# Two hybrid-attention layers, then a state-space and attention mixer with mixture-of-experts

A Trainium2 kernel in Tile, and a series of changes to it. Each change is traced through the code, then its result is given.

Each of the two layers runs `attention` and then `ffn`, with activations held as [128, 512] tiles split into a high and a low fp32r part, so that three TensorE matmuls in `mm3` stand for one fp32 product. `attention` runs three latent-head passes, spills projected heads to the DRAM tiles `hld` and `vd`, reloads them for two chunk passes and three differential passes, and projects all outputs back onto the residual in DRAM. Softmax takes scores from PSUM with VectorE and ScalarE, and `pv` transposes the probabilities and accumulates both heads of a pass in the single `o` bank. All tiles come from tagged pools: in SBUF and PSUM a tile takes a slot at its first write, keeps it until its last access, and later tiles of the tag queue behind it in code order. The framework derives semaphore waits from these accesses, for SBUF, PSUM and the DRAM tiles alike.

## The inputs

The reference program's inputs, by name, type and shape:

~~~text
x: float32 [1, 512, 1024]
positions: int32 [1, 512]
attn_norm: float32 [2, 1024]
w_in: float32 [2, 1024, 2336]
mla_q_norm: float32 [2, 256]
mla_w_uq: float32 [2, 256, 576]
mla_kv_norm: float32 [2, 128]
mla_w_ukv: float32 [2, 128, 768]
diff_lambda: float32 [2, 4, 32]
diff_norm: float32 [2, 384]
chunk_rel_bias: float32 [2, 4, 320]
mla_out_norm: float32 [2, 384]
chunk_out_norm: float32 [2, 256]
w_out: float32 [2, 1024, 1024]
ffn_norm: float32 [2, 1024]
w_ffn_in: float32 [2, 1024, 5632]
ffn_conv_w: float32 [2, 3, 5632]
ffn_conv_b: float32 [2, 5632]
w_ffn_out: float32 [2, 2816, 1024]
final_norm: float32 [1024]
norm_mix_g_2: float32 [1, 1024]
w_in_2: float32 [1, 1024, 4104]
b_forget_2: float32 [1, 8]
q_norm_g_2: float32 [1, 64]
k_norm_g_2: float32 [1, 64]
ssm_A_re_2: float32 [1, 32, 64]
ssm_A_im_2: float32 [1, 32, 64]
ssm_log_dt_2: float32 [1, 32]
ssm_B_re_2: float32 [1, 32, 64, 16]
ssm_B_im_2: float32 [1, 32, 64, 16]
ssm_C_re_2: float32 [1, 32, 16, 64]
ssm_C_im_2: float32 [1, 32, 16, 64]
ssm_D_2: float32 [1, 512]
w_glu_2: float32 [1, 512, 512]
w_proj_attn_2: float32 [1, 512, 1024]
w_proj_ssm_2: float32 [1, 512, 1024]
w_out_2: float32 [1, 1024, 1024]
norm_ffn_g_2: float32 [1, 1024]
w_router_group_2: float32 [1, 1024, 4]
b_router_group_2: float32 [1, 4]
w_router_expert_2: float32 [1, 1024, 32]
b_router_expert_2: float32 [1, 32]
w_expert_gate_2: float32 [1, 32, 1024, 256]
w_expert_up_2: float32 [1, 32, 1024, 256]
w_expert_down_2: float32 [1, 32, 256, 1024]
~~~

## The kernel

This version passes the check below. Parts that the changes do not touch are left out, as marked.

~~~python
import math
from contextlib import ExitStack
import numpy as np
import concourse.bass as bass
import concourse.tile as tile
from concourse import mybir
F32 = mybir.dt.float32
F32R = mybir.dt.float32r
BF16 = mybir.dt.bfloat16
I32 = mybir.dt.int32
AF = mybir.ActivationFunctionType
OP = mybir.AluOpType
AX = mybir.AxisListType
PSUM = bass.MemoryType.PSUM
DRAM = bass.MemoryType.DRAM
S = 512
D = 1024
KD = 8
EPS = 1e-6
NEG = -1e30
LAYERS = 2
DFF = 2816
KF = DFF // 128
QOFF = [0, 128, 384, 768]
QW = 1280
ROPE_INV = [
# ... lines 27 to 32 left out
_C = {}
_o = 0
for _n, _w in (("ident", 128), ("ones", 128), ("mchunk", 128), ("mcausal", 128), ("half", 2),
               ("inv", 1), ("sgn", 1), (None, 0),
               ("hsgn", 1), ("hneg", 1), ("iota", 64), ("npow", 16), ("dmask", 128)):
    if _n is None:
        NCST = _o
# ... lines 40 to 42 left out
NALL = _o
NSLOT = 512
NHB = 20
def _constants():
    c = np.zeros((128, NALL), np.float32)
    i = np.arange(128)
    def put(name, a):
        o, w = _C[name]
        c[:, o:o + w] = a
# ... lines 52 to 70 left out
_M = {}
# ... lines 72 to 75 left out
NMC = _o
def _moe_constants():
    c = np.zeros((128, NMC), np.float32)
    i = np.arange(128)
    def put(name, a):
        o, w = _M[name]
        c[:, o:o + w] = a
    put("ltri", i[:, None] < i[None, :])
    put("i4", np.arange(4))
    put("i8", np.arange(8))
    put("i32", np.arange(32))
    put("thr", np.repeat(np.arange(1, 4), 32) * 128.0 + 0.5)
    put("te", np.tile(np.arange(32), 3))
    put("tj", np.repeat(np.arange(1, 4), 32))
    put("pn", i[:, None] + 1)
    rows = np.zeros((128, 4, 2, 4), np.int32)
    t = 128 * np.arange(4)[None, :] + i[:, None]
# ... lines 93 to 97 left out
def _mtiles(w, cols):
    k = w.shape[0] // 128
    n = len(cols) // 128
    a = w[:, np.asarray(cols)]
    return np.ascontiguousarray(a.reshape(k, 128, n, 128).transpose(2, 1, 0, 3)).reshape(n, 128, k * 128)
def _cols(v):
    return np.ascontiguousarray(v.reshape(-1, 128).T)
SP1 = {"attn": 0, "mq": 8, "mkv": 10, "diff": 11, "mout": 14, "cout": 17, "ffn": 19, "cw": 27, "cb": 27 + 132}
NSP1 = 27 + 132 + 44
SP2 = {"fin": 0, "mix": 8, "ffn": 16, "qg": 24, "kg": 25, "bf": 26}
NSP2 = 27
def _host(inp):
    f = {k: np.asarray(v) for k, v in inp.items()}
    a = {"cst": _constants()}
    a["xT"] = np.ascontiguousarray(f["x"][0].T).reshape(KD, 128, S)
    a["pos"] = f["positions"].astype(np.int32).reshape(1, S)
    r = np.arange
# ... lines 115 to 167 left out
    a["sp2"] = np.concatenate([
        _cols(f["final_norm"]), _cols(f["norm_mix_g_2"][0]), _cols(f["norm_ffn_g_2"][0]),
        np.tile(f["q_norm_g_2"][0], 2)[:, None], np.tile(f["k_norm_g_2"][0], 2)[:, None], bf], 1)
    def two(x, y):
        return np.concatenate([x, y], 0)
# ... lines 173 to 177 left out
    a["mcst"], a["mrow"] = _moe_constants()
    wr = np.concatenate([f["w_router_group_2"][0], f["w_router_expert_2"][0], np.zeros((D, 92), np.float32)], 1)
    a["wr"] = _mtiles(wr, r(128))
    a["br"] = np.concatenate([f["b_router_group_2"][0], f["b_router_expert_2"][0]]).reshape(1, 36)
    a["gffn"] = f["norm_ffn_g_2"].reshape(1, D)
    gu = np.concatenate([f["w_expert_gate_2"][0], f["w_expert_up_2"][0]], 2).reshape(32, 2, 4, 128, 512)
    dn = f["w_expert_down_2"][0].reshape(32, 1, 2, 128, 1024)
    a["we"] = np.concatenate([gu.transpose(0, 1, 3, 2, 4).reshape(32, 2, 128, 2048),
                              dn.transpose(0, 1, 3, 2, 4).reshape(32, 1, 128, 2048)], 1)
    a["ssdt"] = f["ssm_log_dt_2"].reshape(1, 32)
    a["ssd"] = f["ssm_D_2"].reshape(1, 512)
    return a
BUFS = {"xs": 4, "sqa": 1, "PT": 8, "xh": 4, "xl": 4, "ud": 4, "fd": 1, "xrd": 1, "tab": 1, "yb": 1, "ld": 1, "Bd": 1, "hld": 10, "vd": 5}
class K:
    def __init__(self, tc, A, out, stop=None, dbg=None):
        self.tc, self.nc, self.A, self.out = tc, tc.nc, A, out
        self.stop, self.dbg = stop, dbg
        self.n = 0
    def T(self, pool, shape, dt, tag):
        self.n += 1
        return pool.tile(shape, dt, tag=tag, name=f"{tag}_{self.n}", bufs=BUFS.get(tag))
    def run(self):
        nc, tc = self.nc, self.tc
        with ExitStack() as c:
            e = c.enter_context
            self.cp = e(tc.tile_pool(name="cp", bufs=1))
            self.dr = e(tc.tile_pool(name="dr", bufs=2, space=DRAM))
            self.pacc = e(tc.tile_pool(name="pacc", bufs=3, space=PSUM))
            self.ps = e(tc.tile_pool(name="ps", bufs=2, space=PSUM))
            self.pt = e(tc.tile_pool(name="pt", bufs=2, space=PSUM))
            self.po = e(tc.tile_pool(name="po", bufs=1, space=PSUM))
            self.smp = e(tc.tile_pool(name="smp", bufs=6))
            self.late = ExitStack()
            with ExitStack() as c2:
                e = c2.enter_context
                self.wfp = e(tc.tile_pool(name="wfp", bufs=3))
                self.wsp = e(tc.tile_pool(name="wsp", bufs=2))
                self.xp = e(tc.tile_pool(name="xp", bufs=2))
                self.rp = e(tc.tile_pool(name="rp", bufs=1))
                self.hb = e(tc.tile_pool(name="hb", bufs=NHB))
                self.spp = e(tc.tile_pool(name="spp", bufs=2))
                self.vp = e(tc.tile_pool(name="vp", bufs=1))
# ... lines 220 to 225 left out
    def psum(self, pool, tag, shape=(128, 512)):
        return self.T(pool, list(shape), F32, tag)
    def split(self, hi, lo, src, scale=None):
        nc = self.nc
        if scale is None:
            nc.scalar.activation(hi, src, AF.Copy)
            nc.vector.tensor_tensor(lo, src, hi.bitcast(F32), op=OP.subtract)
        else:
            nc.scalar.activation(hi, src, AF.Copy, scale=scale)
            nc.vector.scalar_tensor_tensor(lo, src, scale, hi.bitcast(F32), op0=OP.mult, op1=OP.subtract)
    def mm3(self, out, lh, rh, start, stop):
        mm = self.nc.tensor.matmul
        mm(out, lh[0], rh[0], start=start, stop=False)
        mm(out, lh[0], rh[1], start=False, stop=False)
        self.last_mm = mm(out, lh[1], rh[0], start=False, stop=stop).ins
    def weights(self, src):
        nc = self.nc
        n = src.shape[-1]
        w = self.T(self.wfp, [128, 1024], F32, "w")[:, :n]
        nc.sync.dma_start(w, src)
        hi = self.T(self.wsp, [128, 1024], F32R, "wh")[:, :n]
        lo = self.T(self.wsp, [128, 1024], F32R, "wl")[:, :n]
        self.split(hi, lo, w)
        return hi, lo
    def proj(self, w, o, h, acc, first=True, last=True):
        n = len(h)
        for k in range(n):
            c = slice(o + 128 * k, o + 128 * k + 128)
            self.mm3(acc, (w[0][:, c], w[1][:, c]), h[k], first and k == 0, last and k == n - 1)
    def newton(self, v, n):
# ... lines 256 to 266 left out
        return y
    def tok_sums(self, sqs, rhs, n):
        pt = self.psum(self.pt, "t")
        for t in range(4):
            for i, sq in enumerate(sqs):
                self.nc.tensor.matmul(pt[:, n * t:n * t + n], sq[:, 128 * t:128 * t + 128], rhs,
                                      start=i == 0, stop=i == len(sqs) - 1)
        return pt[:, :4 * n]
    def rstd(self, sqs, width, scale=None):
        nc = self.nc
        pt = self.tok_sums(sqs, self.c("ones")[:, 0:1], 1)
        v = self.T(self.smp, [128, 8], F32, "nv")[:, :4]
        nc.vector.tensor_scalar(v, pt, 1.0 / width, EPS, op0=OP.mult, op1=OP.add)
        y = self.newton(v, 4)
        if scale is not None:
            y2 = self.T(self.smp, [128, 8], F32, "ny")[:, :4]
            nc.vector.tensor_scalar(y2, y, scale, None, op0=OP.mult)
            y = y2
        return y
    def bcast(self, y):
        pt = self.psum(self.pt, "t")
        for t in range(4):
            self.nc.tensor.matmul(pt[:, 128 * t:128 * t + 128], y[:, t:t + 1].to_broadcast([128, 128]),
                                  self.c("ident"), start=True, stop=True)
        return pt
    def bcast_sb(self, y, tag="R"):
        pt = self.bcast(y)
        r = self.T(self.rp, [128, 512], F32, tag)
        self.nc.scalar.copy(r, pt)
        return r
    def c(self, name):
        o, w = _C[name]
        if o >= NCST:
            return self.cst2[:, o - NCST:o - NCST + w]
        return self.cst[:, o:o + w]
# ... lines 302 to 316 left out
    def tables(self):
        nc, A, cp = self.nc, self.A, self.cp
        with self.tc.tile_pool(name="st", bufs=1) as st:
            pi = self.T(st, [128, 512], I32, "pi")
            nc.gpsimd.dma_start(pi, A["pos"].to_broadcast([128, 512]))
            pf = self.T(st, [128, 512], F32, "pf")
            nc.vector.tensor_copy(pf, pi)
            qi = self.T(st, [128, 4], I32, "qi")
            nc.gpsimd.dma_start(qi, A["pos"].rearrange("a (t p) -> p (a t)", p=128))
            posq = self.T(st, [128, 4], F32, "posq")
            nc.vector.tensor_copy(posq, qi)
            nc.vector.tensor_scalar(posq, posq, -1.0, None, op0=OP.mult)
            R = slice(64, 128)
            ang = self.T(st, [128, 512], F32, "ang")
            nc.vector.tensor_scalar(ang[R], pf[R], self.c("inv")[R], None, op0=OP.mult)
            kk = self.T(st, [128, 512], F32, "kk")
            nc.vector.tensor_scalar(kk[R], ang[R], 1.0 / (2 * math.pi), 12582912.0, op0=OP.mult, op1=OP.add)
            nc.vector.tensor_scalar(kk[R], kk[R], 12582912.0, None, op0=OP.subtract)
            self.reduce_2pi(ang[R], kk[R])
            q = slice(64, 96)
            nc.scalar.activation(ang[q], ang[q], AF.Abs)
            nc.vector.tensor_scalar(ang[q], ang[q], -1.0, math.pi / 2, op0=OP.mult, op1=OP.add)
            nc.vector.tensor_scalar(ang[R], ang[R], math.pi, -math.pi, op0=OP.min, op1=OP.max)
            nc.scalar.activation(self.CS[R], ang[R], AF.Sin, scale=self.c("sgn")[R])
            dist = self.T(st, [128, QW], F32, "dist")
            for t in range(4):
                n = 128 * (t + 1)
                nc.scalar.activation(dist[:, QOFF[t]:QOFF[t] + n], pf[:, :n], AF.Abs, bias=posq[:, t:t + 1])
            for h in range(6):
                B = self.T(st, [128, QW], F32, f"B{h % 2}")
                nc.vector.tensor_scalar(B, dist, -(2.0 ** (-8.0 * (h + 1) / 6)) * 32.0 ** 0.5, None, op0=OP.mult)
                nc.gpsimd.dma_start(self.Bd[h], B)
            z = self.T(st, [128, 256], F32, "z")
            nc.gpsimd.memset(z, 0.0)
            self.vt = []
            self.vi = 0
            for i in range(2):
                t = []
                for a in "hl":
                    v = self.T(self.vp, [128, 4, 192], F32R, f"v{a}{i}")
                    nc.vector.tensor_copy(v[:, :, 64:128], z.rearrange("p (a b) -> p a b", a=4))
                    t.append(v)
                self.vt.append(t)
    def reduce_2pi(self, x, k):
        nc = self.nc
        rest = 2 * math.pi
        for bits in (2, 9, 17, None):
            if bits is None:
                p = float(np.float32(rest))
            else:
                p = math.floor(rest * 2.0 ** bits) / 2.0 ** bits
                rest -= p
            nc.vector.scalar_tensor_tensor(x, k, -p, x, op0=OP.mult, op1=OP.add)
    def x_in(self):
        nc, A = self.nc, self.A
        self.xd = [A["xT"][m] for m in range(KD)]
        self.hn = []
        for m in range(KD):
            x = self.T(self.xp, [128, 512], F32, "xs")
            nc.sync.dma_start(x, self.xd[m])
            self.h_tile(x, m, self.sp[:, SP1["attn"] + m:SP1["attn"] + m + 1])
    def h_tile(self, x, m, gain):
        nc = self.nc
        if m == 0:
            self.sqacc = self.T(self.xp, [128, 512], F32, "sqa")
            nc.scalar.activation(self.sqacc, x, AF.Square)
        else:
            sq = self.T(self.xp, [128, 512], F32, "sq")
            nc.scalar.activation(sq, x, AF.Square)
            nc.vector.tensor_tensor(self.sqacc, self.sqacc, sq, op=OP.add)
        hi = self.T(self.hb, [128, 512], F32R, "hb")
        lo = self.T(self.hb, [128, 512], F32R, "hb")
        self.split(hi, lo, x, scale=gain)
        self.hn.append((hi, lo))
    def x_new(self, x, m, gain, xd):
        self.nc.sync.dma_start(xd, x)
        self.h_tile(x, m, gain)
    def xdram(self):
        d = self.T(self.dr, [KD, 128, 512], F32, "xd")
        return [d[m] for m in range(KD)]
    def pv(self, E, vt, hd, o):
        nc = self.nc
        groups = [[(0, 0)], [(1, 0), (3, 384)], [(2, 0)]]
        PT = {}
        for g in groups:
            bank = self.psum(self.pt, "t")
            w = 0
            for kt, off in g:
                for qt in range(kt, 4):
                    c = off + 128 * (qt - kt)
                    nc.tensor.transpose(bank[:, c:c + 128], E[:, QOFF[qt] + 128 * kt:QOFF[qt] + 128 * kt + 128], self.c("ident"))
                    w = max(w, c + 128)
            hi = self.T(self.ap, [128, 512], F32R, "PT")
            lo = self.T(self.ap, [128, 512], F32R, "PT")
            self.split(hi[:, :w], lo[:, :w], bank[:, :w])
            for kt, off in g:
                n = 512 - 128 * kt
                PT[kt] = (hi[:, off:off + n], lo[:, off:off + n])
        vh, vl = vt
        s = slice(64 * hd, 64 * hd + 128)
        for i, kt in enumerate((0, 1, 3, 2)):
            self.mm3(o[:, 128 * kt:512], (vh[:, kt, s], vl[:, kt, s]), PT[kt],
                     hd == 0 and i == 0, hd == 1 and i == 3)
    def vtile(self, src, parts):
        nc = self.nc
        i = self.vi
        self.vi = (i + 1) % len(self.vt)
        hi, lo = self.vt[i]
        bank = self.psum(self.pt, "t")
        bv = bank.rearrange("p (k b c) -> p k b c", k=4, b=2)
        ident = self.c("ident")
        for b, (a, p) in enumerate(zip(src, parts)):
            for k in range(4):
                n = p.stop - p.start
                if n == 128:
                    nc.tensor.transpose(bank[:, 128 * k:128 * k + 128], a[:, 128 * k:128 * k + 128], ident)
                else:
                    nc.tensor.transpose(bv[:, k, b, :], a[p, 128 * k:128 * k + 128], ident[p, p])
        dh = hi.rearrange("p k (b c) -> p k b c", b=3)[:, :, 0:3:2, :]
        dl = lo.rearrange("p k (b c) -> p k b c", b=3)[:, :, 0:3:2, :]
        self.split(dh, dl, bv)
        return hi, lo
    def softmax(self, score, bias=None, scale=1.0, mask=None):
        nc = self.nc
        E = self.T(self.ap, [128, QW], F32, "E")
        sm = self.T(self.smp, [128, 4], F32, "sm")
        for qt in range(4):
            n = 128 * (qt + 1)
            sp = self.psum(self.ps, "s")
            score(qt, sp[:, :n])
            nc.tensor.matmul(sp[:, n - 128:n], self.identb, mask, start=False, stop=True)
            e = E[:, QOFF[qt]:QOFF[qt] + n]
            mx = self.T(self.smp, [128, 1], F32, "mx")
            if bias is None:
                nc.vector.reduce_max(mx, sp[:, :n], axis=AX.X, negate=True)
                nc.scalar.activation(e, sp[:, :n], AF.Exp, bias=mx, accum_out=sm[:, qt:qt + 1])
            else:
                nc.vector.tensor_tensor_reduce(out=e, in0=sp[:, :n], in1=bias(qt, n), scale=-scale, scalar=3.0e38,
                                               op0=OP.add, op1=OP.min, accum_out=mx)
                nc.scalar.activation(e, e, AF.Exp, bias=mx, scale=-1.0, accum_out=sm[:, qt:qt + 1])
        r = self.T(self.smp, [128, 4], F32, "rs")
        nc.vector.reciprocal(r, sm)
        return E, r
    def normalise(self, E, r, eng):
        nc = self.nc
        for qt in range(4):
            e = E[:, QOFF[qt]:QOFF[qt] + 128 * (qt + 1)]
            if eng == "v":
                nc.vector.tensor_scalar(e, e, r[:, qt:qt + 1], None, op0=OP.mult)
            else:
                nc.scalar.activation(e, e, AF.Copy, scale=r[:, qt:qt + 1])
    def layer(self, l):
        tc = self.tc
        if l == 0:
            self.tables()
        with ExitStack() as c:
            e = c.enter_context
            self.ap = e(tc.tile_pool(name=f"ap{l}", bufs=6))
            self.qkp = e(tc.tile_pool(name=f"qk{l}", bufs=18))
            self.tfp = e(tc.tile_pool(name=f"tf{l}", bufs=6))
            self.attention(l)
        with ExitStack() as c:
            e = c.enter_context
            self.hp = e(tc.tile_pool(name=f"hid{l}", bufs=40))
            self.fp = e(tc.tile_pool(name=f"ffn{l}", bufs=3))
            self.ffn(l)
    def attention(self, l):
        nc, tc, A, sp = self.nc, self.tc, self.A, self.sp
        h = self.hn
        wsrc = A["wp"][l]
        HB = lambda dt=F32R: self.T(self.hb, [128, 512], dt, "hb")
        TF = lambda dt=F32: self.T(self.tfp, [128, 512], dt, "tf")
        QK = lambda: self.T(self.qkp, [128, 512], F32R, "qk")
        y = self.rstd([self.sqacc], D)
        R = self.bcast_sb(y)
        lamt = TF()[:, :128]
        nc.gpsimd.dma_start(lamt, A["lam"][l].to_broadcast([128, 128]))
        lv = lamt.rearrange("p (a b c) -> p a b c", a=2, b=2)
        lp = self.T(self.smp, [128, 2, 32], F32, "lp")
        nc.vector.tensor_tensor(lp, lv[:, :, 0, :], lv[:, :, 1, :], op=OP.mult)
        ls = self.T(self.smp, [128, 2], F32, "ls")
        nc.vector.reduce_sum(ls, lp, axis=AX.X)
        le = self.T(self.smp, [128, 2], F32, "le")
        nc.scalar.activation(le, ls, AF.Exp)
        lam = self.T(self.smp, [128, 1], F32, "lam")
        lam_init = 0.8 - 0.6 * math.exp(-0.3 * l)
        nc.vector.tensor_tensor(lam, le[:, 0:1], le[:, 1:2], op=OP.subtract)
        nc.vector.tensor_scalar(lam, lam, lam_init, None, op0=OP.add)
        def gain(name, i):
            return sp[:, SP1[name] + i:SP1[name] + i + 1]
        def mtile(i):
            w = self.weights(wsrc[i])
            acc = self.psum(self.pacc, "acc")
            self.proj(w, 0, h, acc)
            return acc
        def latent(ids, name, width, scale=None):
            hl, sqs = [], []
            for j, i in enumerate(ids):
                acc = mtile(i)
                raw = TF()
                nc.vector.tensor_tensor(raw, acc, R, op=OP.mult)
                sq = self.T(self.xp, [128, 512], F32, "sq")
                nc.scalar.activation(sq, raw, AF.Square)
                sqs.append(sq)
                a, b = QK(), QK()
                self.split(a, b, raw, scale=gain(name, j))
                hl.append((a, b))
            return hl, self.rstd(sqs, width, scale)
        cq, rq = latent((0, 1), "mq", 256, 96.0 ** -0.5)
        ckv, rkv = latent((2,), "mkv", 128)
        pt = self.bcast(rq)
        RQ = self.T(self.rp, [128, 512], F32, "RQ")
        nc.scalar.copy(RQ[0:64], pt[0:64])
        nc.vector.tensor_tensor(RQ[64:128], pt[64:128], self.CS[64:128], op=OP.mult)
        Rkv = self.bcast_sb(rkv, "Rkv")
        acc = mtile(3)
        kt = TF()
        U = slice(64, 128)
        nc.vector.tensor_tensor(kt[U], acc[U], R[U], op=OP.mult)
        nc.vector.tensor_tensor(kt[U], kt[U], self.CS[U], op=OP.mult)
        kr = TF()
        nc.vector.tensor_tensor(kr[64:96], kt[64:96], kt[96:128], op=OP.add)
        nc.vector.tensor_copy(kr[96:128], kr[64:96])
        krh, krl = QK(), QK()
        self.split(krh[U], krl[U], kr[U])
        o_tiles = []
        for p in range(3):
            w = self.weights(A["wu"][l, p])
            qs, ks, vs = [], [], []
            for hd in range(2):
                acc = self.psum(self.pacc, "acc")
                self.proj(w, 256 * hd, cq, acc)
                t = TF()
                nc.vector.tensor_tensor(t, acc, RQ, op=OP.mult)
                q = (QK(), QK())
                self.split(q[0], q[1], t)
                qs.append(q)
                acc = self.psum(self.pacc, "acc")
                self.proj(w, 512 + 128 * hd, ckv, acc)
                t = TF()
                nc.vector.tensor_tensor(t, acc, Rkv, op=OP.mult)
                k = (QK(), QK())
                self.split(k[0][0:64], k[1][0:64], t[0:64])
                for i, s in enumerate((krh, krl)):
                    nc.sync.dma_start(k[i][U].bitcast(F32), s[U].bitcast(F32))
                ks.append(k)
                vs.append(t)
            vt = self.vtile(vs, (U, U))
            o = self.psum(self.po, "o")
            for hd in range(2):
                def score(qt, out, q=qs[hd], k=ks[hd]):
                    c = slice(128 * qt, 128 * qt + 128)
                    n = 128 * (qt + 1)
                    nc.tensor.matmul(out, q[0][:, c], k[0][:, :n], start=True, stop=False)
                    nc.tensor.matmul(out, q[0][:, c], k[1][:, :n], start=False, stop=False)
                    nc.tensor.matmul(out, q[1][:, c], k[0][:, :n], start=False, stop=False)
                E, r = self.softmax(score, mask=self.mchunk)
                self.normalise(E, r, "s")
                self.pv(E, vt, hd, o)
            ot = HB(F32)
            nc.vector.tensor_copy(ot, o)
            o_tiles.append(ot)
        def norm_out(tiles, name, width):
            sqs = []
            for i, t in enumerate(tiles):
                sq = self.T(self.xp, [128, 512], F32, "sq")
                nc.scalar.activation(sq, t, AF.Square)
                if i == 0:
                    sqs = sq
                else:
                    nc.vector.tensor_tensor(sqs, sqs, sq, op=OP.add)
            rr = self.bcast_sb(self.rstd([sqs], width), "Ro")
            res = []
            for i, t in enumerate(tiles):
                nc.vector.scalar_tensor_tensor(t, t, gain(name, i), rr, op0=OP.mult, op1=OP.mult)
                a, b = HB(), HB()
                self.split(a, b, t)
                res.append((a, b))
            return res
        o_all = norm_out(o_tiles, "mout", 384)
        def spill(i):
            acc = mtile(i)
            t = TF()
            nc.vector.tensor_tensor(t, acc, R, op=OP.mult)
            hl = TF(F32R), TF(F32R)
            self.split(hl[0], hl[1], t)
            d = self.T(self.dr, [2, 128, 512], F32, "hld")
            for j in range(2):
                nc.sync.dma_start(d[j], hl[j].bitcast(F32))
            return d
        def spill_v(i):
            acc = mtile(i)
            t = TF()
            nc.vector.tensor_tensor(t, acc, R, op=OP.mult)
            d = self.T(self.dr, [128, 512], F32, "vd")
            nc.sync.dma_start(d, t)
            return d
        def values(d):
            vf = TF()
            nc.sync.dma_start(vf, d)
            return self.vtile([vf], [slice(0, 128)])
        chunk = [(spill(13 + 3 * p), spill(14 + 3 * p), spill_v(15 + 3 * p)) for p in range(2)]
        diff = [(spill(4 + 3 * p), spill(5 + 3 * p), spill_v(6 + 3 * p)) for p in range(3)]
        o_tiles = []
        for p in range(2):
            dq, dk, dv = chunk[p]
            vt = values(dv)
            o = self.psum(self.po, "o")
            for hd in range(2):
                rows = slice(64 * hd, 64 * hd + 64)
                q, k0, k1 = QK(), QK(), QK()
                for g in range(2):
                    gr = slice(64 * g, 64 * g + 64)
                    nc.sync.dma_start(q[gr].bitcast(F32), dq[g, rows, :])
                    nc.sync.dma_start(k0[gr].bitcast(F32), dk[0, rows, :])
                    nc.sync.dma_start(k1[gr].bitcast(F32), dk[1, rows, :])
                TB = TF()
                nc.sync.dma_start(TB, A["tb"][l, 2 * p + hd])
                nc.scalar.activation(TB, TB, AF.Copy, scale=8.0)
                def score(qt, out, q=q, k0=k0, k1=k1):
                    c = slice(128 * qt, 128 * qt + 128)
                    n = 128 * (qt + 1)
                    nc.tensor.matmul(out, q[:, c], k0[:, :n], start=True, stop=False)
                    nc.tensor.matmul(out, q[:, c], k1[:, :n], start=False, stop=False)
                E, r = self.softmax(score, bias=lambda qt, n: TB[:, 384 - 128 * qt:512], scale=0.125, mask=self.mchunk)
                self.normalise(E, r, "s")
                self.pv(E, vt, hd, o)
            ot = HB(F32)
            nc.vector.tensor_copy(ot, o)
            o_tiles.append(ot)
        o_all += norm_out(o_tiles, "cout", 256)
        scale_d = 32.0 ** -0.5
        for p in range(3):
            stacks = []
            for s in range(2):
                d = diff[p][s]
                tiles = []
                for i in range(4):
                    t = QK()
                    for g in range(4):
                        part = g // 2 if s == 0 else g % 2
                        nc.sync.dma_start(t[32 * g:32 * g + 32].bitcast(F32), d[part, 32 * i:32 * i + 32, :])
                    tiles.append(t)
                stacks.append(tiles)
            vt = values(diff[p][2])
            o = self.psum(self.po, "o")
            for hd in range(2):
                B = self.T(self.ap, [128, QW], F32, "E")
                nc.sync.dma_start(B, self.Bd[2 * p + hd])
                es = []
                for m in range(2):
                    def score(qt, out, q=stacks[0][2 * hd + m], k=stacks[1][2 * hd + m]):
                        nc.tensor.matmul(out, q[:, 128 * qt:128 * qt + 128], k[:, :128 * (qt + 1)], start=True, stop=False)
                    es.append(self.softmax(score, bias=lambda qt, n: B[:, QOFF[qt]:QOFF[qt] + n], scale=scale_d, mask=self.mchunk))
                (E0, r0), (E1, r1) = es
                rl = self.T(self.smp, [128, 4], F32, "rs")
                nc.vector.tensor_scalar(rl, r1, lam, None, op0=OP.mult)
                self.normalise(E1, rl, "s")
                for qt in range(4):
                    c = slice(QOFF[qt], QOFF[qt] + 128 * (qt + 1))
                    nc.vector.scalar_tensor_tensor(E0[:, c], E0[:, c], r0[:, qt:qt + 1], E1[:, c], op0=OP.mult, op1=OP.subtract)
                self.pv(E0, vt, hd, o)
            ot = TF()
            nc.vector.tensor_copy(ot, o)
            sq = self.T(self.xp, [128, 512], F32, "sq")
            nc.scalar.activation(sq, ot, AF.Square)
            pt = self.tok_sums([sq], self.c("half"), 2)
            v = self.T(self.smp, [128, 8], F32, "nv")
            nc.vector.tensor_scalar(v, pt, 1.0 / 64, EPS, op0=OP.mult, op1=OP.add)
            yy = self.newton(v, 8)
            rep = self.T(self.tfp, [128, 8, 64], F32, "tf")
            nc.scalar.activation(rep, yy.unsqueeze(2).to_broadcast([128, 8, 64]), AF.Copy, scale=1.0 - lam_init)
            pt = self.psum(self.pt, "t")
            rf = rep.rearrange("p a b -> p (a b)")
            for t in range(4):
                nc.tensor.matmul(pt[:, 128 * t:128 * t + 128], rf[:, 128 * t:128 * t + 128], self.c("ident"), start=True, stop=True)
            nc.vector.scalar_tensor_tensor(ot, ot, gain("diff", p), pt, op0=OP.mult, op1=OP.mult)
            a, b = HB(), HB()
            self.split(a, b, ot)
            o_all.append((a, b))
        xold = self.xd
        self.xd = self.xdram()
        for m in range(KD):
            w = self.weights(A["wo1"][l, m])
            acc = self.psum(self.pacc, "acc")
            self.proj(w, 0, o_all[:7], acc)
            xo = self.T(self.xp, [128, 512], F32, "xs")
            nc.sync.dma_start(xo, xold[m])
            nc.vector.tensor_tensor(xo, acc, xo, op=OP.add)
            nc.sync.dma_start(self.xd[m], xo)
        self.hn = []
        w = self.weights(A["wo2"][l])
        for m in range(KD):
            acc = self.psum(self.pacc, "acc")
            self.proj(w, 128 * m, o_all[7:], acc)
            xo = self.T(self.xp, [128, 512], F32, "xs")
            nc.sync.dma_start(xo, self.xd[m])
            nc.vector.tensor_tensor(xo, acc, xo, op=OP.add)
            self.x_new(xo, m, gain("ffn", m), self.xd[m])
    def ffn(self, l):
        nc, A, sp = self.nc, self.A, self.sp
        h = self.hn
        R = self.bcast_sb(self.rstd([self.sqacc], D))
# ... lines 720 to 734 left out
        for i in range(KF):
# ... lines 736 to 738 left out
            nc.vector.tensor_tensor(u, u, g, op=OP.mult)
            pool, tag = (self.hp, "hid") if i < 20 else (self.hb, "hb")
            hi = self.T(pool, [128, 512], F32R, tag)
            lo = self.T(pool, [128, 512], F32R, tag)
            self.split(hi, lo, u)
            hid.append((hi, lo))
        last = l == LAYERS - 1
        self.sp = self.T(self.spp, [128, NSP1], F32, "sp")
        if not last:
            nc.sync.dma_start(self.sp, A["sp"][l + 1])
        else:
            self.sp = self.sp[:, :NSP2 + 8]
            nc.sync.dma_start(self.sp[:, :NSP2], A["sp2"])
# ... lines 752 to 754 left out
        self.xd = self.xdram()
        for m in range(KD):
            acc = self.psum(self.pacc, "acc")
            for k0, k1 in ((0, 8), (8, 16), (16, 22)):
                w = self.weights(A["wfo"][l, m][:, 128 * k0:128 * k1])
                self.proj(w, 0, hid[k0:k1], acc, first=k0 == 0, last=k1 == KF)
            xo = self.T(self.xp, [128, 512], F32, "xs")
            nc.sync.dma_start(xo, xold[m])
            xn = xo
            nc.vector.tensor_tensor(xn, acc, xo, op=OP.add)
            if not last:
                self.x_new(xn, m, self.sp[:, SP1["attn"] + m:SP1["attn"] + m + 1], self.xd[m])
            else:
                self.last_x(xn, m)
    def last_x(self, xn, m):
        nc = self.nc
        sp = self.sp
        gf = sp[:, SP2["fin"] + m:SP2["fin"] + m + 1]
        if m == 0:
            self.sqacc2 = self.T(self.rp, [128, 512], F32, "Ro")
            nc.scalar.activation(self.sqacc2, xn, AF.Square, scale=gf)
        else:
            sq = self.T(self.xp, [128, 512], F32, "sq")
            nc.scalar.activation(sq, xn, AF.Square, scale=gf)
            nc.vector.tensor_tensor(self.sqacc2, self.sqacc2, sq, op=OP.add)
        self.x_new(xn, m, sp[:, NSP2 + m:NSP2 + m + 1], self.xd[m])
    def mixer(self):
        nc, tc, A = self.nc, self.tc, self.A
        sp = self.sp
        y1 = self.rstd([self.sqacc], D)
        pt = self.tok_sums([self.sqacc2], self.c("ones")[:, 0:1], 1)
        yy = self.T(self.smp, [128, 8], F32, "na")[:, :4]
# ... lines 787 to 792 left out
        nc.vector.tensor_tensor(y12, y1, y2, op=OP.mult)
        self.R1 = self.bcast_sb(y1, "RQ")
        R = self.bcast_sb(y12)
        h = self.hn
        def mtile(i):
            w = self.weights(A["wz"][i])
            acc = self.psum(self.pacc, "acc")
            self.proj(w, 0, h, acc)
            return acc
        def small(w, k, hh):
            acc = self.psum(self.pacc, "acc")
            self.proj(w, 0, hh, acc)
            return acc
        gs = []
        outer = ExitStack()
        self.gsp = outer.enter_context(tc.tile_pool(name="gsp", bufs=8))
        with ExitStack() as c:
            e = c.enter_context
            self.sq_ = e(tc.tile_pool(name="ssm", bufs=1))
            self.sy = e(tc.tile_pool(name="ssy", bufs=8))
            yg = self.ssm(mtile, R)
            for m in range(KD):
                acc = mtile(5 + m)
                t = self.T(self.gsp, [128, 512], F32, "gs")
# ... lines 817 to 833 left out
        with ExitStack() as c:
            e = c.enter_context
            self.yap = e(tc.tile_pool(name="yap", bufs=8))
            with ExitStack() as c2:
                e2 = c2.enter_context
                self.ap = e2(tc.tile_pool(name="ap2", bufs=2))
                self.qkp = e2(tc.tile_pool(name="qk2", bufs=10))
                self.tfp = e2(tc.tile_pool(name="tf2", bufs=4))
                ya = self.forget(mtile, R)
            mp = e(tc.tile_pool(name="mixp", bufs=16))
            gp = e(tc.tile_pool(name="gp", bufs=3))
# ... lines 845 to 859 left out
            mrp = self.late.enter_context(tc.tile_pool(name="mrp", bufs=1, side="right"))
# ... lines 861 to 898 left out
    def ssm(self, mtile, R):
        nc, A, P = self.nc, self.A, self.sq_
        TT = nc.vector.tensor_tensor
        Q = lambda tag, shape=(128, 512): self.T(P, list(shape), F32, tag)
# ... lines 903 to 917 left out
        def turns(x):
            nc.vector.tensor_scalar(k, x, 1.0 / (2 * math.pi), 12582912.0, op0=OP.mult, op1=OP.add)
            nc.vector.tensor_scalar(k, k, 12582912.0, None, op0=OP.subtract)
            self.reduce_2pi(x, k)
        def halves(x, name):
            hi = self.T(P, [128, 32], F32R, name + "h")
            lo = Q(name + "l", (128, 32))
            nc.scalar.activation(hi, x, AF.Copy)
            TT(lo, x, hi.bitcast(F32), op=OP.subtract)
            return hi.bitcast(F32), lo
# ... lines 928 to 974 left out
        for i in range(4):
            gq = slice(8 * i, 8 * i + 8)
            U = Q("U", (128, 8, 64))
# ... lines 978 to 990 left out
            def W4(x):
                return x.unsqueeze(3).to_broadcast([128, 8, 8, 16])
            def C4(x):
                return x.unsqueeze(2).to_broadcast([128, 8, 8, 16])
# ... lines 995 to 1008 left out
            E = Q("Eg", (128, 8, 192))
# ... lines 1010 to 1019 left out
            M = Q("M", (128, 128))
            TT(M, dm[:, 128 * i:128 * i + 128], self.c("dmask"), op=OP.mult)
            TT(M, bank[:, :128], M, op=OP.add)
            KT = Q("KT", (128, 8, 128))
# ... lines 1024 to 1026 left out
            J = lambda x: x[:, gq].unsqueeze(2).to_broadcast([128, 8, 64])
# ... lines 1028 to 1031 left out
            CT, SS = self.sin_cos(P, an, kk, lo, None, self.c("hsgn"))
# ... lines 1033 to 1044 left out
            Z = Q("lo", (128, 8, 64))
# ... lines 1046 to 1050 left out
            Y = Q("ET", (64, 8, 8, 16))
# ... lines 1052 to 1070 left out
    def forget_gate(self, acc, R):
# ... lines 1072 to 1081 left out
        F = self.T(P, [8, 512], F32, "lo")
# ... lines 1083 to 1086 left out
    def forget(self, mtile, R):
        nc, sp = self.nc, self.sp
        TF = lambda: self.T(self.tfp, [128, 512], F32, "tf")
        QK = lambda: self.T(self.qkp, [128, 512], F32R, "qk")
        res = []
        for p in range(4):
# ... lines 1093 to 1121 left out
            for hd in range(2):
# ... lines 1123 to 1129 left out
                B = TF()
                nc.sync.dma_start(B, self.fd[2 * p + hd:2 * p + hd + 1, :].to_broadcast([128, 512]))
                def score(qt, out, q=q, k0=k0, k1=k1):
                    c = slice(128 * qt, 128 * qt + 128)
                    n = 128 * (qt + 1)
                    nc.tensor.matmul(out, q[:, c], k0[:, :n], start=True, stop=False)
                    nc.tensor.matmul(out, q[:, c], k1[:, :n], start=False, stop=False)
# ... lines 1137 to 1145 left out
    def mc(self, name):
        o, w = _M[name]
        return self.mcst[:, o:o + w]
    def moe(self):
        nc, tc, A = self.nc, self.tc, self.A
        with ExitStack() as c:
            e = c.enter_context
            P = e(tc.tile_pool(name="moe", bufs=1))
            self.rt = e(tc.tile_pool(name="rt", bufs=1))
            self.mw = e(tc.tile_pool(name="mw", bufs=3))
            self.mx = e(tc.tile_pool(name="mx", bufs=2))
# ... lines 1157 to 1183 left out
    def dynamic(self, ev, jv):
        nc = self.nc
        we = self.A["we"][bass.ds(ev, 1)].rearrange("a c p f -> (a c) p f")
        sl = self.T(self.mx, [128, 4], I32, "sl")
        src = self.tab.rearrange("(j r) e w -> j r e w", r=128)[bass.ds(jv, 1), :, bass.ds(ev, 1), :]
        nc.sync.dma_start(sl, src.rearrange("a r b w -> (a r) (b w)"))
        return we, sl
# ... lines 1191 to 1203 left out
    def route(self, M):
        nc, tc, A, P = self.nc, self.tc, self.A, self.rt
        TT = nc.vector.tensor_tensor
# ... lines 1207 to 1222 left out
        L = self.T(P, [128, 4, 36], F32, "L")
# ... lines 1224 to 1226 left out
        def exps(x, n, tag):
            mx = self.T(P, [128, 4, 1], F32, tag + "m")
            nc.vector.tensor_reduce(mx, x, axis=AX.X, op=OP.max)
            d = self.T(P, [128, 4, n], F32, tag)
            TT(d, x, mx.to_broadcast([128, 4, n]), op=OP.subtract)
            nc.scalar.activation(d, d, AF.Exp)
            return d
# ... lines 1234 to 1254 left out
        OH = []
# ... lines 1256 to 1320 left out
    def nodep(self, i, key):
        self.tc.declare_no_dep(i.ins, group=key, reason="rows of different slots")
        self.tc.add_to_no_dep_group(key, i.ins)
    def expert(self, i, we, sl):
        nc = self.nc
        ident = self.c("ident")
        IO = bass.IndirectOffsetOnAxis
        W = []
# ... lines 1329 to 1374 left out
def kernel(**inputs):
# ... lines 1376 to 1379 left out
    for name, a in _host(inputs).items():
        a = np.ascontiguousarray(a)
        arrays[f"in_{name}"] = a
        aps[name] = nc.dram_tensor(f"in_{name}", a.shape, mybir.dt.from_np(a.dtype), kind="ExternalInput").ap()
    out = nc.dram_tensor("out_0", (S, D), F32, kind="ExternalOutput").ap()
# ... lines 1385 to 1389 left out
~~~

## The check

Each version is built for the chip and then run in the instruction-level simulator with its race detector on. The run must end, and the outputs must be finite and agree with the reference within bounds. A version can fail by a data race (a PSUM bank conflict among them), a semaphore race, a deadlock, NaN or inf, wrong values, a read of memory that it has not written, or a refusal by the build. The simulator fills memory that was never written with NaN and refuses most reads of bytes that still belong to an earlier tile. Tile gives a tile its slot at its first write; tiles of one tag take their slots in the order in which the code first writes them, while other ready work may be reordered; a deadlock over slots is found when the kernel is built.

## Change 1, to the kernel above

This one passes the check and is taken as given; some later changes start from it.

~~~diff
--- before.py
+++ after.py
@@ -465,6 +465,18 @@
                 nc.vector.tensor_scalar(e, e, r[:, qt:qt + 1], None, op0=OP.mult)
             else:
                 nc.scalar.activation(e, e, AF.Copy, scale=r[:, qt:qt + 1])
+    def o_raw(self, o, i, ofd):
+        nc = self.nc
+        t = self.T(self.tfp, [128, 512], F32, "tf")
+        nc.vector.tensor_copy(t, o)
+        nc.sync.dma_start(ofd[i], t)
+        if i == 0:
+            self.sqo = self.T(self.xp, [128, 512], F32, "sqo")
+            nc.scalar.activation(self.sqo, t, AF.Square)
+        else:
+            sq = self.T(self.xp, [128, 512], F32, "sq")
+            nc.scalar.activation(sq, t, AF.Square)
+            nc.vector.tensor_tensor(self.sqo, self.sqo, sq, op=OP.add)
     def layer(self, l):
         tc = self.tc
         if l == 0:
~~~

## Change 2, on top of change 1

~~~diff
--- before.py
+++ after.py
@@ -187,7 +187,7 @@
     a["ssdt"] = f["ssm_log_dt_2"].reshape(1, 32)
     a["ssd"] = f["ssm_D_2"].reshape(1, 512)
     return a
-BUFS = {"xs": 4, "sqa": 1, "PT": 8, "xh": 4, "xl": 4, "ud": 4, "fd": 1, "xrd": 1, "tab": 1, "yb": 1, "ld": 1, "Bd": 1, "hld": 10, "vd": 5}
+BUFS = {"xs": 2, "sqa": 1, "sqo": 1, "PT": 6, "E": 4, "B": 2, "vf": 1, "od": 1, "ofd": 2, "xh": 4, "xl": 4, "ud": 4, "fd": 1, "xrd": 1, "tab": 1, "yb": 1, "ld": 1, "Bd": 1, "hld": 10, "vd": 5}
 class K:
     def __init__(self, tc, A, out, stop=None, dbg=None):
         self.tc, self.nc, self.A, self.out = tc, tc.nc, A, out
@@ -483,9 +483,10 @@
             self.tables()
         with ExitStack() as c:
             e = c.enter_context
-            self.ap = e(tc.tile_pool(name=f"ap{l}", bufs=6))
-            self.qkp = e(tc.tile_pool(name=f"qk{l}", bufs=18))
-            self.tfp = e(tc.tile_pool(name=f"tf{l}", bufs=6))
+            self.ap = e(tc.tile_pool(name=f"ap{l}", bufs=4))
+            self.qkp = e(tc.tile_pool(name=f"qk{l}", bufs=14))
+            self.stp = e(tc.tile_pool(name=f"st{l}", bufs=8))
+            self.tfp = e(tc.tile_pool(name=f"tf{l}", bufs=5))
             self.attention(l)
         with ExitStack() as c:
             e = c.enter_context
@@ -499,6 +500,7 @@
         HB = lambda dt=F32R: self.T(self.hb, [128, 512], dt, "hb")
         TF = lambda dt=F32: self.T(self.tfp, [128, 512], dt, "tf")
         QK = lambda: self.T(self.qkp, [128, 512], F32R, "qk")
+        ST = lambda: self.T(self.stp, [128, 512], F32R, "st")
         y = self.rstd([self.sqacc], D)
         R = self.bcast_sb(y)
         lamt = TF()[:, :128]
@@ -551,7 +553,20 @@
         nc.vector.tensor_copy(kr[96:128], kr[64:96])
         krh, krl = QK(), QK()
         self.split(krh[U], krl[U], kr[U])
-        o_tiles = []
+        od = self.T(self.dr, [KD, 2, 128, 512], F32, "od")
+        def put(j, t):
+            a, b = TF(F32R), TF(F32R)
+            self.split(a, b, t)
+            for i, v in enumerate((a, b)):
+                nc.sync.dma_start(od[j, i], v.bitcast(F32))
+        def norm_out(ofd, n, name, j):
+            rr = self.bcast_sb(self.rstd([self.sqo], 128 * n), "Ro")
+            for i in range(n):
+                t = TF()
+                nc.sync.dma_start(t, ofd[i])
+                nc.vector.scalar_tensor_tensor(t, t, gain(name, i), rr, op0=OP.mult, op1=OP.mult)
+                put(j + i, t)
+        ofd = self.T(self.dr, [3, 128, 512], F32, "ofd")
         for p in range(3):
             w = self.weights(A["wu"][l, p])
             qs, ks, vs = [], [], []
@@ -585,27 +600,8 @@
                 E, r = self.softmax(score, mask=self.mchunk)
                 self.normalise(E, r, "s")
                 self.pv(E, vt, hd, o)
-            ot = HB(F32)
-            nc.vector.tensor_copy(ot, o)
-            o_tiles.append(ot)
-        def norm_out(tiles, name, width):
-            sqs = []
-            for i, t in enumerate(tiles):
-                sq = self.T(self.xp, [128, 512], F32, "sq")
-                nc.scalar.activation(sq, t, AF.Square)
-                if i == 0:
-                    sqs = sq
-                else:
-                    nc.vector.tensor_tensor(sqs, sqs, sq, op=OP.add)
-            rr = self.bcast_sb(self.rstd([sqs], width), "Ro")
-            res = []
-            for i, t in enumerate(tiles):
-                nc.vector.scalar_tensor_tensor(t, t, gain(name, i), rr, op0=OP.mult, op1=OP.mult)
-                a, b = HB(), HB()
-                self.split(a, b, t)
-                res.append((a, b))
-            return res
-        o_all = norm_out(o_tiles, "mout", 384)
+            self.o_raw(o, p, ofd)
+        norm_out(ofd, 3, "mout", 0)
         def spill(i):
             acc = mtile(i)
             t = TF()
@@ -624,12 +620,11 @@
             nc.sync.dma_start(d, t)
             return d
         def values(d):
-            vf = TF()
+            vf = self.T(self.tfp, [128, 512], F32, "vf")
             nc.sync.dma_start(vf, d)
             return self.vtile([vf], [slice(0, 128)])
         chunk = [(spill(13 + 3 * p), spill(14 + 3 * p), spill_v(15 + 3 * p)) for p in range(2)]
-        diff = [(spill(4 + 3 * p), spill(5 + 3 * p), spill_v(6 + 3 * p)) for p in range(3)]
-        o_tiles = []
+        ofd = self.T(self.dr, [3, 128, 512], F32, "ofd")
         for p in range(2):
             dq, dk, dv = chunk[p]
             vt = values(dv)
@@ -651,29 +646,28 @@
                     nc.tensor.matmul(out, q[:, c], k0[:, :n], start=True, stop=False)
                     nc.tensor.matmul(out, q[:, c], k1[:, :n], start=False, stop=False)
                 E, r = self.softmax(score, bias=lambda qt, n: TB[:, 384 - 128 * qt:512], scale=0.125, mask=self.mchunk)
-                self.normalise(E, r, "s")
+                self.normalise(E, r, "v")
                 self.pv(E, vt, hd, o)
-            ot = HB(F32)
-            nc.vector.tensor_copy(ot, o)
-            o_tiles.append(ot)
-        o_all += norm_out(o_tiles, "cout", 256)
+            self.o_raw(o, p, ofd)
+        norm_out(ofd, 2, "cout", 3)
         scale_d = 32.0 ** -0.5
         for p in range(3):
+            diff = (spill(4 + 3 * p), spill(5 + 3 * p), spill_v(6 + 3 * p))
             stacks = []
             for s in range(2):
-                d = diff[p][s]
+                d = diff[s]
                 tiles = []
                 for i in range(4):
-                    t = QK()
+                    t = ST()
                     for g in range(4):
                         part = g // 2 if s == 0 else g % 2
                         nc.sync.dma_start(t[32 * g:32 * g + 32].bitcast(F32), d[part, 32 * i:32 * i + 32, :])
                     tiles.append(t)
                 stacks.append(tiles)
-            vt = values(diff[p][2])
+            vt = values(diff[2])
             o = self.psum(self.po, "o")
             for hd in range(2):
-                B = self.T(self.ap, [128, QW], F32, "E")
+                B = self.T(self.ap, [128, QW], F32, "B")
                 nc.sync.dma_start(B, self.Bd[2 * p + hd])
                 es = []
                 for m in range(2):
@@ -703,8 +697,12 @@
             for t in range(4):
                 nc.tensor.matmul(pt[:, 128 * t:128 * t + 128], rf[:, 128 * t:128 * t + 128], self.c("ident"), start=True, stop=True)
             nc.vector.scalar_tensor_tensor(ot, ot, gain("diff", p), pt, op0=OP.mult, op1=OP.mult)
+            put(5 + p, ot)
+        o_all = []
+        for j in range(KD):
             a, b = HB(), HB()
-            self.split(a, b, ot)
+            for i, v in enumerate((a, b)):
+                nc.sync.dma_start(v.bitcast(F32), od[j, i])
             o_all.append((a, b))
         xold = self.xd
         self.xd = self.xdram()
~~~

Attention outputs now pass through the DRAM tiles `ofd` and `od` and return to `hb` tiles before the output projection, the `diff` spills move into their loop, and buffer counts are re-cut. Two things are to be checked: whether the tiles of `h`, live until the last `diff` spill, and those of `o_all` can share the 20 `hb` slots, and whether every read of `ofd` and `od` follows its write.

`h` is eight pairs, 16 of the 20 `hb` slots, and its last readers are the projections of the `diff` spills at `p` = 2. Before them nothing else in `attention` takes `hb`: `o_raw`, `norm_out` and `put` work in `tf`, `values` in `vf`. The only `HB()` calls stand in the closing `for j in range(KD)` loop. Four of its 16 tiles find free slots and twelve wait for `h`. The spills wait on `acc`, weights and `tf` tiles of earlier passes, none of which needs `hb`, so that wait ends.

`o_raw` stores `ofd[i]` and `norm_out` loads it later; `put` stores `od` for j = 0 to 2, 3 to 4 and 5 to 7, the 16 slices that the closing loop loads. Each load waits on its store's semaphore, the order that the Trainium skill, "DMA: Bandwidth & Descriptors", asks for.

`qk` has 14 slots against 8 long-lived tiles and 8 per `wu` pass. Head 1's `k` pair takes slots that head 0's scores return, and those scores need no later tile.

Verdict: it passes the check.

Result: the version passed the check.

## Change 3, on top of change 2

~~~diff
--- before.py
+++ after.py
@@ -631,13 +631,13 @@
             o = self.psum(self.po, "o")
             for hd in range(2):
                 rows = slice(64 * hd, 64 * hd + 64)
-                q, k0, k1 = QK(), QK(), QK()
+                q, k0, k1 = ST(), ST(), ST()
                 for g in range(2):
                     gr = slice(64 * g, 64 * g + 64)
                     nc.sync.dma_start(q[gr].bitcast(F32), dq[g, rows, :])
                     nc.sync.dma_start(k0[gr].bitcast(F32), dk[0, rows, :])
                     nc.sync.dma_start(k1[gr].bitcast(F32), dk[1, rows, :])
-                TB = TF()
+                TB = self.T(self.ap, [128, QW], F32, "B")[:, :512]
                 nc.sync.dma_start(TB, A["tb"][l, 2 * p + hd])
                 nc.scalar.activation(TB, TB, AF.Copy, scale=8.0)
                 def score(qt, out, q=q, k0=k0, k1=k1):
~~~

In the chunk heads, `q`, `k0` and `k1` now come from `stp`, and `TB` becomes the first 512 columns of a `B` tile in `ap`. Two things are to be checked: whether the 8 `st` slots serve both the chunk heads and the eight stack tiles of each `diff` pass, and whether the two `B` slots rotate with only written columns of `TB` being read.

Each chunk head takes three `st` tiles, and two 64-row DMAs fill every one. Four heads ask for 12 against 8 slots: the first two heads take six, the third takes two for `q` and `k0`, and its `k1` waits for the first head. That head's eight score matmuls read only its own tiles and need `s` and `E` slots, so its three slots return. The stack tiles follow in code order, eight per pass, exactly the slot count; the first score needs the first and fifth of them. For slots, a later pass waits only on scores whose eight tiles are already placed.

A layer writes four `TB` tiles and six `B` tiles through two slots. A `TB` is done after its head's four `tensor_tensor_reduce` reads, a `B` after its head's two softmaxes, so each third tile waits on finished work. The DMA and the `Copy` cover `[:, :512]`, and the bias reads `TB[:, 384 - 128 * qt:512]`, 128 to 512 columns inside that. Columns 512 to 1279 are read only through `B`, whose DMA fills all 1280.

Verdict: it passes the check.

Result: the version passed the check.

## Change 4, on top of change 1

~~~diff
--- before.py
+++ after.py
@@ -187,7 +187,7 @@
     a["ssdt"] = f["ssm_log_dt_2"].reshape(1, 32)
     a["ssd"] = f["ssm_D_2"].reshape(1, 512)
     return a
-BUFS = {"xs": 4, "sqa": 1, "PT": 8, "xh": 4, "xl": 4, "ud": 4, "fd": 1, "xrd": 1, "tab": 1, "yb": 1, "ld": 1, "Bd": 1, "hld": 10, "vd": 5}
+BUFS = {"xs": 2, "sqa": 1, "sqo": 1, "PT": 6, "E": 4, "B": 2, "vf": 1, "od": 1, "ofd": 2, "xh": 4, "xl": 4, "ud": 4, "fd": 1, "xrd": 1, "tab": 1, "yb": 1, "ld": 1, "Bd": 1, "hld": 10, "vd": 5}
 class K:
     def __init__(self, tc, A, out, stop=None, dbg=None):
         self.tc, self.nc, self.A, self.out = tc, tc.nc, A, out
@@ -628,7 +628,6 @@
             nc.sync.dma_start(vf, d)
             return self.vtile([vf], [slice(0, 128)])
         chunk = [(spill(13 + 3 * p), spill(14 + 3 * p), spill_v(15 + 3 * p)) for p in range(2)]
-        diff = [(spill(4 + 3 * p), spill(5 + 3 * p), spill_v(6 + 3 * p)) for p in range(3)]
         o_tiles = []
         for p in range(2):
             dq, dk, dv = chunk[p]
@@ -651,7 +650,7 @@
                     nc.tensor.matmul(out, q[:, c], k0[:, :n], start=True, stop=False)
                     nc.tensor.matmul(out, q[:, c], k1[:, :n], start=False, stop=False)
                 E, r = self.softmax(score, bias=lambda qt, n: TB[:, 384 - 128 * qt:512], scale=0.125, mask=self.mchunk)
-                self.normalise(E, r, "s")
+                self.normalise(E, r, "v")
                 self.pv(E, vt, hd, o)
             ot = HB(F32)
             nc.vector.tensor_copy(ot, o)
@@ -659,9 +658,10 @@
         o_all += norm_out(o_tiles, "cout", 256)
         scale_d = 32.0 ** -0.5
         for p in range(3):
+            diff = (spill(4 + 3 * p), spill(5 + 3 * p), spill_v(6 + 3 * p))
             stacks = []
             for s in range(2):
-                d = diff[p][s]
+                d = diff[s]
                 tiles = []
                 for i in range(4):
                     t = QK()
@@ -670,7 +670,7 @@
                         nc.sync.dma_start(t[32 * g:32 * g + 32].bitcast(F32), d[part, 32 * i:32 * i + 32, :])
                     tiles.append(t)
                 stacks.append(tiles)
-            vt = values(diff[p][2])
+            vt = values(diff[2])
             o = self.psum(self.po, "o")
             for hd in range(2):
                 B = self.T(self.ap, [128, QW], F32, "E")
~~~

Several counts in `BUFS` change, the `diff` spills move from before the chunk loop into the `diff` loop, and the chunk heads normalise on the vector engine. Two things are to be checked: whether the four `E` slots cover `B`, `E0` and `E1` as they rotate, and whether the `hb` tiles that `norm_out` and `ot` need can get slots while `h` stays live for the later spills.

`B`, `E0` and `E1` all carry the tag "E", now with 4 slots. One head holds three, and the fourth takes the next head's `B`. The second softmax is the last reader of `B`, the subtract the last of `E1`, and the transposes in `pv` the last of `E0`. The four rotate as long as `pv` can proceed, which needs `o`.

At `norm_out(o_tiles, "mout", 384)`, `h` holds 16 `hb` slots and the three `ot` tiles hold 3; the first `a` takes the 20th. Its partner `b` has none. The first `ot` is released only after the subtract that writes `b`, so only `h` can give slots, and `h` is read until the `diff` spills at `p` = 2.

Those projections need `acc`. Its three slots fill with pass 1's spills, each held until its `t = TF()` is written. In `tf` order that `t` stands behind pass 0's `ot = TF()`, a copy of pass 0's `o`. The one `o` slot is held by chunk pass 0 until its `ot = HB(F32)` is written, and in `hb` order that tile stands behind `b`. The circle is closed.

Verdict: it deadlocks.

Result: the version deadlocked.

~~~text
DeadlockException: Deadlock detected!
Tile raw_961_3700 (needed by I-3701, InstMemset from kernel.py::738) is waiting for a slot of tag 'raw' of pool 'ffn0' (bufs=3); all of that tag's slots are held by raw_941_3580, raw_947_3618, raw_955_3662.
Tile sp_2546_11240 (needed by I-11241, InstDMACopy from kernel.py::763) is waiting for a slot of tag 'sp' of pool 'spp' (bufs=2); all of that tag's slots are held by sp_1245_5353, sp_2_97.
Tile xs_857_3220 (needed by I-3221, InstDMACopy from kernel.py::716) is waiting for a slot of tag 'xs' of pool 'xp' (bufs=2); all of that tag's slots are held by xs_847_3156, xs_852_3188.
[cut]
~~~

## Change 5, to the kernel above

~~~diff
--- before.py
+++ after.py
@@ -616,7 +616,6 @@
             nc.sync.dma_start(vf, d)
             return self.vtile([vf], [slice(0, 128)])
         chunk = [(spill(13 + 3 * p), spill(14 + 3 * p), spill_v(15 + 3 * p)) for p in range(2)]
-        diff = [(spill(4 + 3 * p), spill(5 + 3 * p), spill_v(6 + 3 * p)) for p in range(3)]
         o_tiles = []
         for p in range(2):
             dq, dk, dv = chunk[p]
@@ -639,7 +638,7 @@
                     nc.tensor.matmul(out, q[:, c], k0[:, :n], start=True, stop=False)
                     nc.tensor.matmul(out, q[:, c], k1[:, :n], start=False, stop=False)
                 E, r = self.softmax(score, bias=lambda qt, n: TB[:, 384 - 128 * qt:512], scale=0.125, mask=self.mchunk)
-                self.normalise(E, r, "s")
+                self.normalise(E, r, "v")
                 self.pv(E, vt, hd, o)
             ot = HB(F32)
             nc.vector.tensor_copy(ot, o)
@@ -647,9 +646,10 @@
         o_all += norm_out(o_tiles, "cout", 256)
         scale_d = 32.0 ** -0.5
         for p in range(3):
+            diff = (spill(4 + 3 * p), spill(5 + 3 * p), spill_v(6 + 3 * p))
             stacks = []
             for s in range(2):
-                d = diff[p][s]
+                d = diff[s]
                 tiles = []
                 for i in range(4):
                     t = QK()
@@ -658,7 +658,7 @@
                         nc.sync.dma_start(t[32 * g:32 * g + 32].bitcast(F32), d[part, 32 * i:32 * i + 32, :])
                     tiles.append(t)
                 stacks.append(tiles)
-            vt = values(diff[p][2])
+            vt = values(diff[2])
             o = self.psum(self.po, "o")
             for hd in range(2):
                 B = self.T(self.ap, [128, QW], F32, "E")
~~~

The `diff` spills move from before the chunk loop to the start of each `diff` pass, and the chunk heads normalise on the vector engine. Two things are to be checked: whether `norm_out` and the chunk `ot` can obtain `hb` slots while `h` is held for the moved spills, and whether each `hld` and `vd` tile is read by its own pass.

When `norm_out(o_tiles, "mout", 384)` starts, `h` holds 16 of the 20 `hb` slots and the `ot` tiles of the `wu` passes hold 3. The first `a` takes the last one, and `split` cannot write `b`. The first `ot` stays held because that same subtract reads it. Slots can come only from `h`, whose last readers are now the `diff` spills at `p` = 2.

Those spills never get there. The three `pacc` slots hold the projections of pass 1, each until its `t = TF()` is written. Code order in `tf` puts those behind pass 0's `ot = TF()`, which copies pass 0's `o`. That `o` queues for the one `po` slot, held by chunk pass 0 until `nc.vector.tensor_copy(ot, o)` writes an `HB(F32)` tile. That tile queues behind `b`: `b` waits on `h`, `h` on `acc`, `acc` on `t`, `t` on `o`, and `o` on `b`.

The DRAM tiles take no part, and each pass reads its own.

Verdict: it deadlocks.

Result: the version deadlocked.

~~~text
DeadlockException: Deadlock detected!
Tile sp_2546_11240 (needed by I-11241, InstDMACopy from kernel.py::751) is waiting for a slot of tag 'sp' of pool 'spp' (bufs=2); all of that tag's slots are held by sp_1245_5353, sp_2_97.
Tile xs_867_3284 (needed by I-3285, InstDMACopy from kernel.py::704) is waiting for a slot of tag 'xs' of pool 'xp' (bufs=4); all of that tag's slots are held by xs_847_3156, xs_852_3188, xs_857_3220, xs_862_3252.
Tile hb_330_1229 (needed by I-1231, InstTensorTensor from kernel.py::232) is waiting for a slot of tag 'hb' of pool 'hb' (bufs=20); all of that tag's slots are held by hb_10_113, hb_13_121, hb_14_122, hb_17_130, hb_18_131, hb_190_738, hb_21_139, hb_22_140, hb_252_962, hb_25_148, hb_26_149, hb_29_157, hb_30_158, hb_314_1186, hb_329_1228, hb_33_166, hb_34_167, hb_5_103, hb_6_104, hb_9_112.
[cut]
~~~

## Change 6, to the kernel above

~~~diff
--- before.py
+++ after.py
@@ -471,9 +471,10 @@
             self.tables()
         with ExitStack() as c:
             e = c.enter_context
-            self.ap = e(tc.tile_pool(name=f"ap{l}", bufs=6))
-            self.qkp = e(tc.tile_pool(name=f"qk{l}", bufs=18))
-            self.tfp = e(tc.tile_pool(name=f"tf{l}", bufs=6))
+            self.ap = e(tc.tile_pool(name=f"ap{l}", bufs=4))
+            self.qkp = e(tc.tile_pool(name=f"qk{l}", bufs=14))
+            self.stp = e(tc.tile_pool(name=f"st{l}", bufs=8))
+            self.tfp = e(tc.tile_pool(name=f"tf{l}", bufs=5))
             self.attention(l)
         with ExitStack() as c:
             e = c.enter_context
@@ -487,6 +488,7 @@
         HB = lambda dt=F32R: self.T(self.hb, [128, 512], dt, "hb")
         TF = lambda dt=F32: self.T(self.tfp, [128, 512], dt, "tf")
         QK = lambda: self.T(self.qkp, [128, 512], F32R, "qk")
+        ST = lambda: self.T(self.stp, [128, 512], F32R, "st")
         y = self.rstd([self.sqacc], D)
         R = self.bcast_sb(y)
         lamt = TF()[:, :128]
~~~

The default buffer counts of `ap`, `qkp` and `tfp` fall to 4, 14 and 5, and a pool `stp` with a helper `ST` is added. Two things are to be checked: whether 14 `qk` slots let each `wu` pass proceed with `cq`, `ckv`, `krh` and `krl` live, and whether 4 `E` slots and 5 `tf` slots cover the tiles held at once in the `diff` loop.

`cq` holds four `qk` tiles, `ckv` two, `krh` and `krl` two: 8 live through all `wu` passes, leaving 6 of 14. A pass writes `q` and `k` for head 0 and `q` for head 1, which is 6, so head 1's `k` pair must wait. Head 0's `score` reads only head 0's `q` and `k`, and its softmax writes the tags `s`, `E`, `sm`, `mx` and `rs`, none queued behind a `qk` tile. It runs ahead of the blocked `split`, and after its last `qt` four slots return. The eight stack tiles of a `diff` pass also fit 14.

"E" is absent from `BUFS`, so it has 4 slots. A head holds `B`, `E0` and `E1`, and the fourth slot takes the next `B`. The next `E0` takes the slot that the old `B` leaves after the second softmax; the subtract then returns `E1` and the transposes in `pv` return `E0`. In `tf` a `diff` pass holds `vf`, `ot` and `rep`, three of 5. A spill also needs three, `t` and two `hl`, which return after the split and the stores. A `wu` pass writes four `t`, and a chunk pass `vf` and two `TB`, which fit 5 too. `stp` gets no tile.

Verdict: it passes the check.

Result: the version passed the check.
